# A change to a kernel

A Trainium2 kernel in Tile for eight cores. Each change is traced through the code before it is run; then its result is given, and at the end why.

## The inputs

From the reference program:

~~~python
D_MODEL = 2048
BATCH = 1
SEQ = 512
DEPTH = 1
PLE_DIM = 256
SG_HEADS = 4
SG_HEAD_DIM = 128
SG_WIDTH = SG_HEADS * SG_HEAD_DIM
SG_CHUNK = 128
SC_GROUPS = 4
SC_GROUP_DIM = 128
SC_WIDTH = SC_GROUPS * SC_GROUP_DIM
SC_KERNEL = 3
GDN_HEADS = 8
GDN_HEAD_DIM = 128
GDN_WIDTH = GDN_HEADS * GDN_HEAD_DIM
GDN_CONV = 4
GDN_CHUNK = 64
MIX_WIDTH = SG_WIDTH + SC_WIDTH + GDN_WIDTH
D_FF = 4 * D_MODEL
EPS = 1e-6
IN_SIZES = (2 * SG_WIDTH, 3 * SC_WIDTH, 3 * GDN_WIDTH, GDN_WIDTH, GDN_HEADS, GDN_HEADS)
IN_COLS = int(sum(IN_SIZES))
IN_SPLITS = [int(s) for s in np.cumsum(IN_SIZES)[:-1]]
kernel_name = "hybrid_sgu_shortconv_gdn_block"
_first_inputs = setup_float32
_narrow_inputs = setup_float32
~~~

The reference program's inputs, by name, type and shape, before any split over the cores:

~~~text
x: bfloat16 [1, 512, 2048]
p: bfloat16 [1, 1, 512, 256]
norm_mix: bfloat16 [1, 2048]
w_in: bfloat16 [1, 2048, 6672]
sg_ln_g: bfloat16 [1, 512]
sg_ln_b: bfloat16 [1, 512]
sg_w: bfloat16 [1, 4, 128, 128]
sg_b: bfloat16 [1, 4, 128]
sc_conv: bfloat16 [1, 3, 512]
gdn_conv: bfloat16 [1, 4, 3072]
gdn_a_log: bfloat16 [1, 8]
gdn_dt_bias: bfloat16 [1, 8]
gdn_norm: bfloat16 [1, 128]
out_norm_a: bfloat16 [1, 512]
out_norm_b: bfloat16 [1, 512]
w_o: bfloat16 [1, 2048, 2048]
norm_ffn: bfloat16 [1, 2048]
w_ff1: bfloat16 [1, 2048, 8192]
w_ff2: bfloat16 [1, 8192, 2048]
norm_ple: bfloat16 [1, 2048]
w_ple_gate: bfloat16 [1, 2048, 2048]
w_ple_proj: bfloat16 [1, 256, 2048]
norm_final: bfloat16 [2048]
~~~

## The kernel

This version passes the check below. Parts that the changes do not touch are left out, as marked.

~~~python
import math
from collections import deque
import numpy as np
import ml_dtypes
from concourse import mybir, bass
BF = mybir.dt.bfloat16
F32 = mybir.dt.float32
OP = mybir.AluOpType
AF = mybir.ActivationFunctionType
G8 = [list(range(8))]
ALL = ("core_a", "core_b", "hbm")
PAIR = ("core_a", "core_b")
EPS = 1e-6
def input_shard_spec():
    return {
        "sg_ln_g": (None, PAIR),
        "sg_ln_b": (None, PAIR),
        "sg_w": (None, PAIR, None, None),
        "sg_b": (None, PAIR, None),
        "sc_conv": (None, None, PAIR),
        "gdn_a_log": (None, ALL),
        "gdn_dt_bias": (None, ALL),
# ... lines 23 to 29 left out
R_SC, R_GN, R_OA, R_OB, R_SB, R_NF, R_PLE, R_B = 0, 3, 4, 5, 6, 7, 9, 25
def constants():
    i = np.arange(128)
    I, J = i[:, None], i[None, :]
# ... lines 34 to 44 left out
def kernel(tc, ins, outs):
    nc = tc.nc
    out = outs[0]
    PE, DV, AC, PO, SP = nc.tensor, nc.vector, nc.scalar, nc.gpsimd, nc.sync
# ... lines 49 to 52 left out
    with tc.sbuf_pool(name="big", bufs=1) as big, tc.sbuf_pool(name="sb", bufs=1) as sb, tc.psum_pool(name="ps", bufs=1) as pp:
        BANKS = {"A": (0, 2), "B": (2, 4), "C": (6, 2)}
        def bank(name, tag, dt=F32):
            first, n = BANKS[tag]
            return pp.tile([128, 512 if dt == F32 else 1024], dt, name=name, tag=tag, bufs=n, offset=first * 2048)
        def one_bank(name, i):
            return pp.tile([128, 512], F32, name=name, offset=i * 2048)
        def st(shape, dt, name, **kw):
            return sb.tile(shape, dt, name=name, **kw)
        def at(off, shape, name, dt=BF, **kw):
            return big.tile(shape, dt, name=name, offset=off, **kw)
        def after(waiter, earlier):
            tc.add_manual_dep(waiter.ins, earlier.ins.name, mybir.DependencyInfo(mybir.DependencyClass.Sync, mybir.DependencyReason.DATA), reason="paced load")
# ... lines 66 to 71 left out
        rrow = st([128, 514], BF, "rrow")
# ... lines 73 to 78 left out
        def keep_busy(n):
            for _ in range(n):
                PE.matmul(dumb[:], lhsT=dum[:, 0:128], rhs=dum[:], start=True, stop=True)
        with tc.manual_schedule(engines={mybir.EngineType.PE, mybir.EngineType.Activation, mybir.EngineType.DVE, mybir.EngineType.Pool}):
# ... lines 83 to 94 left out
            C = {n: cbt[:, j - 2, :] for j, n in enumerate(cn) if j >= 2}
# ... lines 96 to 98 left out
            def wload(off, col, n, name, dyn):
                t = at(off, [128, 16, n], name)
                SP.dma_start(out=t[:], in_=wbig[:, :, bass.ds(col + dyn * n, n)])
                return t
# ... lines 103 to 124 left out
            def load_ff1(i):
                return SP.dma_start(out=wf1[i][:], in_=ins["w_ff1"][0].rearrange("(k p) c -> p k c", p=128)[:, :, i * 256:(i + 1) * 256])
# ... lines 127 to 149 left out
            AC.activation(out=eal[:], in_=dtb[:, 1:2], func=AF.Exp)
            def rsq(o, i):
                PO.tensor_tensor(out=o, in0=i, in1=mhalf[:, 0:o.shape[-1]], op=OP.pow)
            def param_cols(prm, n, name, tag="A"):
                b = bank(name + "b", tag, BF)
                PE.transpose(b[:, 0:n], prm[:], ident[0:n, 0:n])
                t = st([128, n], F32, name)
                DV.tensor_copy(out=t[:], in_=b[:, 0:n])
                return t
# ... lines 159 to 177 left out
            def ab_mm(i):
                for k in range(16):
                    PE.matmul(ab[:, i * 16:i * 16 + 16], lhsT=xnT[:, k, 2 + i * 128:2 + i * 128 + 128], rhs=w_ab[:, k, :], start=(k == 0), stop=(k == 15))
# ... lines 181 to 197 left out
            def xh_copy(q):
                AC.copy(out=xh[:, q * 4:q * 4 + 4, :], in_=xnT[:, q * 4:q * 4 + 4, bass.ds(tha, 258)])
            xh_copy(0)
            xh_copy(1)
            def rows_diag(r, n):
                dd = at(147712, [128, 4, 128], "rsd", tag="rsd", bufs=2)
                for c in range(n):
                    DV.tensor_scalar(out=dd[:, c, :], in0=ident, scalar1=r[:, c:c + 1], scalar2=None, op0=OP.mult)
                return dd
            def rows_mm(dd, n, name, tag):
                w = bank(name + "rw", tag)
                for c in range(n):
                    PE.matmul(w[:, c * 128:(c + 1) * 128], lhsT=onesb[:], rhs=dd[:, c, :], start=True, stop=True)
                return w
            def sum_cols(sq, n, name, tag):
                b = bank(name + "ss", tag)
                for c in range(n):
                    PE.matmul(b[:, c:c + 1], lhsT=sq[:, c * 128:(c + 1) * 128], rhs=onesb[:, 0:1], start=True, stop=True)
                return b[:, 0:n]
# ... lines 217 to 235 left out
            owed = [0.0]
            def fill(us):
                owed[0] += us
                while todo and owed[0] > 0:
                    cost, f = todo.popleft()
                    owed[0] -= cost
                    f()
                if not todo:
                    owed[0] = 0.0
            def need(key):
                while key not in V:
                    fill(0.01 - owed[0])
            def later(cost, f):
                todo.append((cost, f))
            V = {}
            def mm_job(name, n_mm, cost, mm, tag="A"):
                def step(i):
                    def f():
                        if i == 0:
                            V[name] = bank(name, tag)
                        mm(V[name], i)
                    return f
                return [(cost, step(i)) for i in range(n_mm)]
            def proj_job(w, name):
                return mm_job(name, 16, 0.263, lambda b, k: PE.matmul(b[:], lhsT=w[:, k, :], rhs=xnT[:, k, 2:514], start=(k == 0), stop=(k == 15)))
            def silu2(y, name):
                th = at(143616, [128, 512], "th", tag="th", bufs=2)
                AC.activation(out=th[:], in_=y, func=AF.Tanh, scale=0.5)
                o = st([128, 512], BF, name)
                DV.scalar_tensor_tensor(out=o[:], in0=th[:], scalar=1.0, in1=y, op0=OP.add, op1=OP.mult)
                return o
            def pre_(name):
                pre = st([128, 515], BF, "pre", tag="pre", bufs=2)
                DV.memset(pre[:, 0:3], 0.0)
                DV.tensor_tensor(out=pre[:, 3:515], in0=V[name + "p"][:], in1=rrow[:, 2:514], op=OP.mult)
                V[name + "pre"] = pre
            def cv_(s, name):
                pre = V[name + "pre"]
                cv = bank(name + "cv", "A")
                for j in range(4):
                    PE.matmul(cv[:], lhsT=dgc[:, 4 * s + j, :], rhs=pre[:, j:j + 512], start=(j == 0), stop=(j == 3))
                V[name + "2"] = silu2(cv[:], name + "2")
            def sq_(name):
                sq = at(145664, [128, 512], "sq", tag="sq", bufs=2)
                AC.activation(out=sq[:], in_=V[name + "2"][:], func=AF.Square)
                V[name + "sq"] = sq
            def tok(src, name, tag):
                b = bank(name, tag, BF)
                for c in range(4):
                    PE.transpose(b[:, c * 128:(c + 1) * 128], src[:, c * 128:(c + 1) * 128], ident)
                return b[:, 0:512].rearrange("p (c d) -> p c d", c=4)
            def bc(col):
                return col.unsqueeze(2).broadcast_to([128, 4, 128])
            CH = [slice(c * 128, (c + 1) * 128) for c in range(4)]
# ... lines 290 to 299 left out
            def vt_():
                vt = tok(V["v2"], "vt", "C")
                DV.tensor_tensor(out=vk[:, :, 0:128], in0=vt, in1=bc(V["hbr"][:]), op=OP.mult)
                V["vt"] = vt
            def q_ss():
                b = sum_cols(V["qsq"][:], 4, "q", "C")
                bq = st([128, 4], F32, "bq")
                DV.tensor_scalar(out=bq[:], in0=b, scalar1=4 * EPS, scalar2=128 * EPS, op0=OP.add, op1=OP.mult)
                V["bq"] = bq
# ... lines 309 to 315 left out
            def own():
                rh = st([128, 258], BF, "rh")
                PO.tensor_copy(out=rh[:], in_=rrow[:, bass.ds(th_, 258)])
                rh2 = st([128, 258], BF, "rh2")
                PO.tensor_tensor(out=rh2[:], in0=rh[:], in1=rh[:], op=OP.mult)
                rxh = st([128, 2], F32, "rxh")
                PO.tensor_copy(out=rxh[:], in_=rx[:, bass.ds((pidp % 2) * 2, 2)])
                V.update(rh=rh, rh2=rh2, rxh=rxh)
            def uv_mm(b, i):
                n, k = i // 16, i % 16
                PE.matmul(b[:, n * 256:(n + 1) * 256], lhsT=xh[:, k, 2 + n * 128:2 + n * 128 + 128], rhs=wsg[:, k, :, :].rearrange("p a b -> p (a b)"), start=(k == 0), stop=(k == 15))
            def qk_():
                qn = V["q2"]
                qe = at(134400, [128, 512], "qe")
                PO.tensor_tensor(out=qe[:], in0=qn[:], in1=erow[:], op=OP.mult)
                V["qe"] = qe
                b = bank("qk", "C")
                for c in range(4):
                    PE.matmul(b[:, CH[c]], lhsT=V["k2"][:, CH[c]], rhs=qn[:, CH[c]], start=True, stop=True)
                qks = at(131328, [128, 512], "qks")
                AC.copy(out=qks[:], in_=b[:])
                b2 = bank("dec2", "C", BF)
                for c in range(4):
                    PE.transpose(b2[:, CH[c]], dec1[:, c, :], ident)
                intra = at(133376, [128, 512], "intra")
                DV.tensor_tensor(out=intra[:], in0=qks[:], in1=b2[:, 0:512], op=OP.mult)
                V["intra"] = intra
            ujob = mm_job("uv", 32, 0.132, uv_mm)
            todo.extend(ujob[0:2])
            later(0.1, q_ss)
            def params_b():
                V["pcB"] = param_cols(prmB, R_B, "pcB", "C")
                for j in range(3):
                    PO.tensor_scalar(out=dgc[:, 12 + j, :], in0=ident, scalar1=V["pcB"][:, R_SC + j:R_SC + j + 1], scalar2=None, op0=OP.mult)
                sgm = st([128, 128], BF, "sgm")
                PO.tensor_tensor(out=sgm[:], in0=sgw_raw[:], in1=C["tril"], op=OP.mult)
                V["sgm"] = sgm
            later(0.1, params_b)
            later(0.4, qk_)
            todo.extend(ujob[2:8])
            def z_():
                zs = st([128, 512], BF, "zs")
                DV.tensor_tensor(out=zs[:], in0=V["zb"][:], in1=rrow[:, 2:514], op=OP.mult)
                z2 = silu2(zs[:], "z2")
                zg = at(137472, [128, 512], "zg")
                DV.tensor_scalar(out=zg[:], in0=z2[:], scalar1=V["pcB"][:, R_GN:R_GN + 1], scalar2=0.5, op0=OP.mult, op1=OP.mult)
                V["zg"] = zg
            later(0, z_)
            todo.extend(ujob[8:32])
            def gelu_():
                uv = V["uv"]
                us = st([128, 512], BF, "us")
                for n in range(2):
                    AC.activation(out=us[:, n * 256:(n + 1) * 256], in_=uv[:, n * 256:(n + 1) * 256], func=AF.Copy, scale=V["rxh"][:, n:n + 1])
                x2 = at(157952, [128, 512], "x2")
                PO.tensor_tensor(out=x2[:], in0=us[:], in1=us[:], op=OP.mult)
                DV.tensor_scalar(out=x2[:], in0=x2[:], scalar1=0.044715, scalar2=1.0, op0=OP.mult, op1=OP.add)
                DV.tensor_tensor(out=x2[:], in0=x2[:], in1=us[:], op=OP.mult)
                gth = at(149760, [128, 512], "gth")
                AC.activation(out=gth[:], in_=x2[:], func=AF.Tanh, scale=math.sqrt(2 / math.pi))
                g2 = at(150784, [128, 2, 2, 128], "g2")
                DV.scalar_tensor_tensor(out=g2[:].rearrange("p a b c -> p (a b c)"), in0=gth[:], scalar=1.0, in1=us[:], op0=OP.add, op1=OP.mult)
                V["g2"] = g2
                V["vh"] = []
                for n in range(2):
                    bs = st([128, 6], F32, "bs", tag="bs", bufs=2)
                    DV.bn_stats(out=bs[:], in_=g2[:, n, 1, :])
                    mv = st([128, 2], F32, "mv", tag="mv", bufs=2)
                    DV.bn_aggr(out=mv[:], in_=bs[:])
                    rl = st([128, 1], F32, "rl", tag="rl", bufs=2)
                    DV.tensor_scalar(out=rl[:], in0=mv[:, 1:2], scalar1=4 * EPS, scalar2=None, op0=OP.add)
                    rsq(rl[:], rl[:])
                    vh = st([128, 128], BF, "vh", tag="vh", bufs=2)
                    DV.tensor_scalar(out=vh[:], in0=g2[:, n, 1, :], scalar1=mv[:, 0:1], scalar2=rl[:], op0=OP.subtract, op1=OP.mult)
                    DV.tensor_tensor(out=vh[:], in0=vh[:], in1=lnb[:, 0, :], op=OP.mult)
                    DV.tensor_tensor(out=vh[:], in0=vh[:], in1=lnb[:, 1, :], op=OP.add)
                    V["vh"].append(vh)
            def sc_mm(j):
                lo, n = (2, 256) if j == 0 else (0, 258)
                return mm_job("scp%d" % j, 16, 0.134, lambda b, k: PE.matmul(b[:, 0:n], lhsT=wsc[:, k, j, :], rhs=xh[:, k, lo:258], start=(k == 0), stop=(k == 15)))
            s1, s2, s0 = sc_mm(1), sc_mm(2), sc_mm(0)
            todo.extend(s1[0:2])
            later(0, gelu_)
            def sgf_():
                b = bank("sgwT", "C", BF)
                PE.transpose(b[:, 0:128], V["sgm"][:], ident)
                sgwT = st([128, 128], BF, "sgwT")
                DV.tensor_copy(out=sgwT[:], in_=b[:, 0:128])
                fb = bank("fb", "C")
                for n in range(2):
                    PE.matmul(fb[:, n * 128:(n + 1) * 128], lhsT=sgwT[:], rhs=V["vh"][n][:], start=True, stop=True)
                V["ya"] = []
                ssa = st([128, 2], F32, "ssa")
                for n in range(2):
                    ya = st([128, 128], BF, "ya", tag="ya", bufs=2)
                    DV.scalar_tensor_tensor(out=ya[:], in0=fb[:, n * 128:(n + 1) * 128], scalar=V["pcB"][:, R_SB:R_SB + 1], in1=V["g2"][:, n, 0, :], op0=OP.add, op1=OP.mult)
                    AC.activation(out=st([128, 512], BF, "jk", tag="jk")[:, 0:128], in_=ya[:], func=AF.Square, accum_out=ssa[:, n:n + 1])
                    V["ya"].append(ya)
                ra = st([128, 2], F32, "ra")
                DV.tensor_scalar(out=ra[:], in0=ssa[:], scalar1=1.0 / 128, scalar2=4 * EPS, op0=OP.mult, op1=OP.add)
                rsq(ra[:], ra[:])
                V["da"] = []
                for n in range(2):
                    da = st([128, 128], BF, "da", tag="da", bufs=2)
                    DV.tensor_scalar(out=da[:], in0=ident, scalar1=ra[:, n:n + 1], scalar2=None, op0=OP.mult)
                    V["da"].append(da)
            todo.extend(s1[2:16])
            todo.extend(s2[0:1])
            ysg = st([128, 256], BF, "ysg")
            ysc = st([128, 256], BF, "ysc")
            def yat_():
                b = bank("yaT", "C")
                for n in range(2):
                    PE.matmul(b[:, n * 128:(n + 1) * 128], lhsT=V["ya"][n][:], rhs=V["da"][n][:], start=True, stop=True)
                AC.activation(out=ysg[:], in_=b[:, 0:256], func=AF.Copy, scale=V["pcB"][:, R_OA:R_OA + 1])
            def sc1_():
                gcs_ = st([128, 258], BF, "gcs")
                DV.tensor_tensor(out=gcs_[:], in0=V["scp1"][:, 0:258], in1=V["rh2"][:], op=OP.mult)
                V["gcs"] = gcs_
            def sc2_():
                gm = st([128, 258], BF, "gm")
                DV.tensor_tensor(out=gm[:], in0=V["scp2"][:, 0:258], in1=V["gcs"][:], op=OP.mult)
                V["gm"] = gm
            def sccv_():
                gbs = st([128, 256], BF, "gbs")
                DV.tensor_tensor(out=gbs[:], in0=V["scp0"][:, 0:256], in1=V["rh"][:, 2:258], op=OP.mult)
                cv = bank("sccv", "A")
                for j in range(3):
                    PE.matmul(cv[:, 0:256], lhsT=dgc[:, 12 + j, :], rhs=V["gm"][:, j:j + 256], start=(j == 0), stop=(j == 2))
                yb = st([128, 256], BF, "yb")
                DV.tensor_tensor(out=yb[:], in0=cv[:, 0:256], in1=gbs[:], op=OP.mult)
                ybq = st([128, 256], BF, "ybq")
                AC.activation(out=ybq[:], in_=yb[:], func=AF.Square)
                V.update(yb=yb, ybq=ybq)
            later(0, sc1_)
            todo.extend(s2[1:16])
            later(0.2, sgf_)
            todo.extend(s0[0:1])
            later(0, sc2_)
            todo.extend(s0[1:16])
            later(0.14, yat_)
            later(0, lambda: send(2, ysg))
            later(0.4, sccv_)
            def y_ss():
                b = sum_cols(V["ybq"][:], 2, "y", "C")
                v = st([128, 2], F32, "yv")
                DV.tensor_scalar(out=v[:], in0=b, scalar1=1.0 / 128, scalar2=EPS, op0=OP.mult, op1=OP.add)
                rsq(v[:], v[:])
                V["ydd"] = rows_diag(v, 2)
            def y_out():
                w = rows_mm(V["ydd"], 2, "y", "C")
                DV.scalar_tensor_tensor(out=ysc[:], in0=V["yb"][:], scalar=V["pcB"][:, R_OB:R_OB + 1], in1=w[:, 0:256], op0=OP.mult, op1=OP.mult)
            later(0.8, y_ss)
            later(1.5, y_out)
            later(0, lambda: send(3, ysc))
            kjob = proj_job(wk, "kp")
            for _, f in kjob[0:8]:
                f()
            xr = rows_mm(rdx, 4, "x", "C")
            AC.copy(out=rrow[:, 2:514], in_=xr[:])
            bt = st([128, 4], F32, "bt")
            AC.activation(out=bt[:], in_=bv[:], func=AF.Tanh, scale=0.5)
            xh_copy(2)
            xh_copy(3)
            b = bank("prmGb", "B", BF)
            for s_ in range(3):
                PE.transpose(b[:, s_ * 4:s_ * 4 + 4], prmG[:, s_, :], ident[0:4, 0:4])
            pcG = st([128, 12], F32, "pcG")
            DV.tensor_copy(out=pcG[:], in_=b[:, 0:12])
            for j in (4, 5, 6, 7):
                DV.tensor_scalar(out=dgc[:, j, :], in0=ident, scalar1=pcG[:, j:j + 1], scalar2=None, op0=OP.mult)
            triu = at(158976, [128, 128], "triu", F32)
            DV.tensor_copy(out=triu[:], in_=C["triu"])
            for j in (8, 9, 10, 11, 0, 1, 2, 3):
                PO.tensor_scalar(out=dgc[:, j, :], in0=ident, scalar1=pcG[:, j:j + 1], scalar2=None, op0=OP.mult)
            for _, f in kjob[8:16]:
                f()
            gsm = bank("gsm", "C")
            PE.matmul(gsm[:, 0:4], lhsT=triu[:], rhs=gv[:], start=True, stop=True)
            PE.matmul(gsm[:, 4:8], lhsT=ones32[:], rhs=gv[:], start=True, stop=True)
            grow = bank("grow", "C")
            for c in range(4):
                PE.matmul(grow[:, CH[c]], lhsT=gv[:, c:c + 1].broadcast_to([128, 128]), rhs=triu[:], start=True, stop=True)
            pre_("k")
            gcol = st([128, 8], F32, "gcol")
# ... lines 501 to 503 left out
            for c in range(4):
                DV.scalar_tensor_tensor(out=d1[:, c, :], in0=grow[:, CH[c]], scalar=gcol[:, c:c + 1], in1=C["up"], op0=OP.subtract, op1=OP.add)
            own()
            cv_(1, "k")
# ... lines 508 to 526 left out
            UT = [None, None]
            def mask(e, s):
                e.tensor_tensor(out=nM[s][:], in0=negA[:], in1=C["m%d" % s].unsqueeze(1).broadcast_to([128, 4, 128]), op=OP.mult)
# ... lines 530 to 548 left out
            def scal_a():
                DV.tensor_tensor(out=gd[:], in0=gcol[:, 4:8], in1=gcol[:, 0:4], op=OP.subtract)
                AC.activation(out=egc[:, 0:8], in_=gcol[:], func=AF.Exp)
                AC.activation(out=egc[:, 8:12], in_=gd[:], func=AF.Exp)
                AC.activation(out=erow[:], in_=grow[:], func=AF.Exp)
            def scal_b():
                DV.tensor_tensor(out=bex[:], in0=beta[:], in1=egc[:, 0:4], op=OP.mult)
                DV.tensor_tensor(out=bex[:], in0=bex[:], in1=kr2[:], op=OP.mult)
                DV.scalar_tensor_tensor(out=hbr[:], in0=beta[:], scalar=0.5, in1=kr[:], op0=OP.mult, op1=OP.mult)
                V["hbr"] = hbr
            def kt_():
                V["kt"] = tok(k2_, "kt", "C")
            def kbe_():
                DV.tensor_tensor(out=vk[:, :, 128:256], in0=V["kt"], in1=bc(bex[:]), op=OP.mult)
            def ktail_():
                DV.tensor_tensor(out=ktail[:], in0=V["kt"], in1=bc(egc[:, 8:12]), op=OP.mult)
            extra = deque([scal_a, scal_b, kt_, kbe_, ktail_])
            Ws = [None, None]
            def half(name, i):
                return pp.tile([128, 512], F32, name=name, tag="inv%d" % i, bufs=1, offset=(2 + i) * 2048)
            def w_part(s, g):
                w = half("w%d%d" % (s, g), g)
                for c in range(2):
                    PE.matmul(w[:, CH[c]], lhsT=nM[s][:, 2 * g + c, :], rhs=ident if s == 0 else UT[g][:, 0, CH[c]], start=True, stop=True)
                if s:
                    Ws[g] = st([128, 256], BF, "W", tag="W%d" % g, bufs=2)
                DV.tensor_tensor(out=Ws[g][:] if s else UT[g][:, 0, :], in0=w[:, 0:256], in1=ident2, op=OP.add)
            def ut_part(s, g):
# ... lines 577 to 581 left out
                if s < 6:
                    t = half("t%d%d" % (s, g), 2 + g)
                    for c in range(2):
                        PE.matmul(t[:, CH[c]], lhsT=Ws[g][:, CH[c]], rhs=UT[g][:, 1, CH[c]], start=True, stop=True)
                    AC.copy(out=n_[:, 1, :], in_=t[:, 0:256])
                UT[g] = n_
            w_part(0, 0)
            w_part(0, 1)
            fill(0.5)
            for s in range(1, 7):
                w_part(s, 0)
                if s > 1:
                    ut_part(s - 1, 1)
                fill(0.6)
                ut_part(s, 0)
                w_part(s, 1)
                if extra:
                    extra.popleft()()
                fill(0.6)
            ut_part(6, 1)
            U = [UT[c // 2][:, 0, (c % 2) * 128:(c % 2) * 128 + 128] for c in range(4)]
            need("vt")
            sol = at(126208, [128, 4, 256], "sol")
            for c2 in range(2):
                b = bank("sol", "B")
                for c in range(2):
                    cc = c2 * 2 + c
                    PE.matmul(b[:, c * 256:(c + 1) * 256], lhsT=U[cc], rhs=vk[:, cc, :], start=True, stop=True)
                (DV.tensor_copy if c2 else AC.copy)(out=sol[:, c2 * 2:c2 * 2 + 2, :], in_=b[:].rearrange("p (c d) -> p c d", c=2))
            b = bank("kcdT", "B")
            for c in range(1, 4):
                PE.matmul(b[:, CH[c]], lhsT=vk[:, c, 128:256], rhs=U[c], start=True, stop=True)
            nkcdT = at(136448, [128, 512], "nkcdT")
            DV.tensor_scalar(out=nkcdT[:, 128:512], in0=b[:, 128:512], scalar1=-1.0, scalar2=None, op0=OP.mult)
            fill(0.4)
            yA = [at(102656 + 4096 * h, [128, 8, 256], "yA%d" % h) for h in range(4)]
            order = []
            ex = tc.collective(replica_groups=G8, shared_outs=[t[:] for t in yA], sems=4)
            xc = ex.__enter__()
            def send(j, src):
                xc.remote_dma_broadcast_einops(yA[j][:], src[:], remote_sem=xc.sems[j], repeat="R p f -> S p R f")
                order.append(j)
            S = [None] * 4
            ob = [None, None]
            vnew = st([128, 4, 128], BF, "vnew")
            need("intra")
            qe, intra = V["qe"], V["intra"]
            mn = at(135424, [128, 512], "mn")
            sb_ = [None] * 3
            def s_first(c):
                sb_[c] = bank("sb%d" % c, "B")
                PE.matmul(sb_[c][:, 0:128], lhsT=ktail[:, c, :], rhs=sol[:, c, 0:128], start=True, stop=(c == 0))
            def o_part(c):
                if c % 2 == 0:
                    ob[c // 2] = bank("ob%d" % c, "B")
                o_ = ob[c // 2][:, CH[c % 2]]
                if c:
                    PE.matmul(o_, lhsT=S[c][:], rhs=qe[:, CH[c]], start=True, stop=False)
                    PE.matmul(o_, lhsT=vnew[:, c, :], rhs=intra[:, CH[c]], start=False, stop=True)
                else:
                    PE.matmul(o_, lhsT=sol[:, 0, 0:128], rhs=intra[:, 0:128], start=True, stop=True)
            def v_part(c):
                vb = bank("vn%d" % c, "B")
                PE.matmul(vb[:, 0:128], lhsT=nkcdT[:, CH[c]], rhs=S[c][:], start=True, stop=True)
                DV.tensor_tensor(out=vnew[:, c, :], in0=vb[:, 0:128], in1=sol[:, c, 0:128], op=OP.add)
            def mn_part(c):
                b = bank("mn%d" % c, "B")
                PE.matmul(b[:, 0:128], lhsT=sol[:, c, 128:256], rhs=ktail[:, c, :], start=True, stop=True)
                AC.activation(out=mn[:, CH[c]], in_=b[:, 0:128], func=AF.Copy, scale=-1.0)
            def s_next(c):
                S[c + 1] = st([128, 128], BF, "S%d" % c)
                if c:
                    PE.matmul(sb_[c][:, 0:128], lhsT=mn[:, CH[c]], rhs=S[c][:], start=False, stop=True)
                    DV.scalar_tensor_tensor(out=S[c + 1][:], in0=S[c][:], scalar=egc[:, 4 + c:5 + c], in1=sb_[c][:, 0:128], op0=OP.mult, op1=OP.add)
                else:
                    DV.tensor_copy(out=S[1][:], in_=sb_[0][:, 0:128])
            yc = [None, None]
            def o_norm_a(h):
                need("zg")
                osq = st([128, 256], BF, "osq", tag="osq", bufs=2)
                AC.activation(out=osq[:], in_=ob[h][:, 0:256], func=AF.Square)
                V["osq%d" % h] = osq
                og = at(138496 + 512 * h, [128, 256], "og%d" % h)
                DV.tensor_tensor(out=og[:], in0=ob[h][:, 0:256], in1=V["zg"][:, h * 256:h * 256 + 256], op=OP.mult)
                V["og%d" % h] = og
            def o_norm_b(h):
                b = sum_cols(V["osq%d" % h][:], 2, "o%d" % h, "B")
                v = st([128, 2], F32, "ov", tag="ov", bufs=2)
                DV.scalar_tensor_tensor(out=v[:], in0=b, scalar=1.0 / 128, in1=V["bq"][:, 2 * h:2 * h + 2], op0=OP.mult, op1=OP.add)
                rsq(v[:], v[:])
                V["odd%d" % h] = rows_diag(v, 2)
            def o_norm_c(h):
                w = rows_mm(V["odd%d" % h], 2, "o%d" % h, "B")
                yc[h] = st([128, 256], BF, "yc%d" % h)
                DV.tensor_tensor(out=yc[h][:], in0=w[:, 0:256], in1=V["og%d" % h][:], op=OP.mult)
            s_first(0)
            s_next(0)
            mn_part(1)
            mn_part(2)
            s_first(1)
            fill(0.4)
            v_part(1)
            s_next(1)
            o_part(0)
            fill(0.4)
            o_part(1)
            fill(0.1)
            o_norm_a(0)
            v_part(2)
            s_first(2)
            s_next(2)
            fill(0.4)
            o_norm_b(0)
            o_part(2)
            fill(0.3)
            v_part(3)
            fill(0.4)
            o_part(3)
            o_norm_a(1)
            fill(0.3)
            o_norm_c(0)
            send(0, yc[0])
            o_norm_b(1)
            fill(1.4)
            o_norm_c(1)
            send(1, yc[1])
            fill(99.0)
            for j in order:
                xc.wait_inc(xc.sems[j], 16, acquire=[yA[j][:]])
            ex.__exit__(None, None, None)
            pcB = V["pcB"]
            hg = at(135424, [128, 2, 512], "hg")
            hr = at(137472, [128, 8, 2, 64], "hr")
            h2 = [bank("h2_%d" % c, "C") for c in range(2)]
            CT = [slice(0, 128), slice(128, 256)]
            for ct in range(2):
                PE.matmul(h2[ct][:], lhsT=rrow[:, 0:1].broadcast_to([128, 128]), rhs=wo[:, 0:2, :], start=True, stop=False)
                for i in range(4):
                    PE.matmul(h2[ct][:, CH[i]], lhsT=xown[:, i, CT[ct]], rhs=ident, start=False, stop=False)
            def wo_part(j, ct, last):
                if j < 2:
                    for k in range(8):
                        PE.matmul(h2[ct][:, j * 256:j * 256 + 256], lhsT=wo[:, 8 + k, CT[ct]], rhs=yA[j][:, k, :], start=False, stop=(last and k == 7))
                else:
                    for k in range(4):
                        PE.matmul(h2[ct][:], lhsT=wo[:, 4 * (j - 2) + k, CT[ct]], rhs=yA[j][:, 2 * k:2 * k + 2, :], start=False, stop=(last and k == 3))
            for j in order[:3]:
                for ct in range(2):
                    wo_part(j, ct, False)
            hA = [at(119040 + 8192 * c, [128, 8, 512], "hA%d" % c) for c in range(2)]
            hT = st([128, 16, 64], BF, "hT")
            with tc.collective(replica_groups=G8, shared_outs=[hA[0][:], hA[1][:], hT[:]], sems=3) as cc:
                for ct in range(2):
                    wo_part(order[3], ct, True)
                    AC.activation(out=hg[:, ct, :], in_=h2[ct][:], func=AF.Copy, scale=pcB[:, R_NF + ct:R_NF + ct + 1])
                    cc.remote_dma_broadcast_einops(hA[ct][:], hg[:, ct, :], remote_sem=cc.sems[ct], repeat="R p f -> S p R f")
                    DV.tensor_copy(out=hr[:, :, ct, :].rearrange("p s (h t) -> p h s t", h=2), in_=h2[ct][:].rearrange("p (h s t) -> p h s t", h=2, s=8))
                cc.remote_dma_broadcast_einops(hT[:].rearrange("p (r a) f -> p r a f", a=2), hr[:], remote_sem=cc.sems[2], rearrange="R p S a f -> S p R a f")
                for ct in range(2):
                    cc.wait_inc(cc.sems[ct], 16, acquire=[hA[ct][:]])
                cc.wait_inc(cc.sems[2], 16, acquire=[hT[:]])
            hid = at(135424, [128, 8, 512], "hid")
            def ff1_part(b, m, ct):
                first = None
                for r in range(8):
                    i_ = PE.matmul(b[:], lhsT=wf1[m // 2][:, 2 * r + ct, (m % 2) * 128:(m % 2) * 128 + 128], rhs=hA[ct][:, r, :], start=(ct == 0 and r == 0), stop=(ct == 1 and r == 7))
                    first = first or i_
                return first
            def ff1_end(b, m):
                r = st([128, 512], BF, "rl1", tag="rl1", bufs=2)
                AC.activation(out=r[:], in_=b[:], func=AF.Relu)
                DV.tensor_tensor(out=hid[:, m, :], in0=r[:], in1=r[:], op=OP.mult)
            wf2 = [at(4096 * k, [128, 2048], "wf2_%d" % k) for k in range(8)]
            wg = [at((32896 if k < 8 else 86272) + 4096 * (k % 8), [128, 2048], "wg%d" % k) for k in range(16)]
            wp = at(65792, [128, 2, 2048], "wp")
            def load_gate(k):
                after(SP.dma_start(out=wg[k][:], in_=ins["w_ple_gate"][0, k * 128:(k + 1) * 128, :]), firsts[0])
            dumb2 = one_bank("dumb2", 5)
            for _ in range(6):
                PE.matmul(dumb2[:], lhsT=wo[:, 0, 0:128], rhs=wo[:, 0:2, :], start=True, stop=True)
            fb1 = [one_bank("f1_%d" % m, m) for m in range(4)]
            firsts = [ff1_part(fb1[m], m, 0) for m in range(4)]
            after(load_ff1(2), firsts[0])
            after(load_ff1(3), firsts[0])
# ... lines 766 to 770 left out
            for m in range(4):
                ff1_part(fb1[m], m, 1)
                ff1_end(fb1[m], m)
            for k in range(8, 12):
                load_gate(k)
            hq = at(82176, [128, 16, 64], "hq")
            PO.tensor_tensor(out=hq[:], in0=hT[:], in1=hT[:], op=OP.mult)
            def f1_full(m):
                b = one_bank("f1_%d" % m, m - 4)
                ff1_part(b, m, 0)
                ff1_part(b, m, 1)
                ff1_end(b, m)
            b = one_bank("hss", 6)
            for k in range(16):
                PE.matmul(b[0:64, 0:1], lhsT=hq[:, k, :], rhs=onesb[:, 0:1], start=(k == 0), stop=(k == 15))
            rv = st([64, 1], F32, "rv")
            DV.tensor_scalar(out=rv[:], in0=b[0:64, 0:1], scalar1=1.0 / 2048, scalar2=EPS, op0=OP.mult, op1=OP.add)
            DV.reciprocal(out=rv[:], in_=rv[:])
            rdg = st([64, 64], F32, "rdg")
            DV.tensor_scalar(out=rdg[:], in0=ident[0:64, 0:64], scalar1=rv[:], scalar2=None, op0=OP.mult)
            f1_full(4)
            b = one_bank("r2b", 7)
            PE.matmul(b[:, 0:64], lhsT=ones32[0:64, :], rhs=rdg[:], start=True, stop=True)
            r2 = st([128, 64], F32, "r2")
            DV.tensor_copy(out=r2[:], in_=b[:, 0:64])
            b = pp.tile([128, 1024], BF, name="ptp", offset=6 * 2048)
            for k in range(2):
                PE.transpose(b[:, k * 64:(k + 1) * 64], pt[:, k * 128:(k + 1) * 128], ident[0:64, 0:64])
            pT = st([128, 2, 64], BF, "pT")
            DV.tensor_copy(out=pT[:].rearrange("p a b -> p (a b)"), in_=b[:, 0:128])
# ... lines 801 to 814 left out
            PIECES = [[(0, 8), (8, 8)], [(0, 6), (6, 6), (12, 2), (14, 2)]]
# ... lines 816 to 828 left out
            def ff2_tile(h, j):
                q = [i for i, (lo, n) in enumerate(PIECES[h]) if lo <= j < lo + n][0]
                lo, n = PIECES[h][q]
                b = pp.tile([128, 512], F32, name="f2", tag="f2", bufs=2, offset=0)
# ... lines 833 to 835 left out
                if j == lo + n - 1:
                    sem = cc.sems[2 * h + q]
                    cc.remote_dma_broadcast_einops(rcv[h][q][:], snd[h][q][:], remote_sem=sem, rearrange="R p S a f -> S p R a f")
                    cc.wait_inc(sem, 16, acquire=[rcv[h][q][:]])
            def sum_piece(h, q):
                lo, n = PIECES[h][q]
# ... lines 842 to 878 left out
            E_ = {}
            def ep_a(h):
                v = st([128, 1], F32, "r3h%d" % h)
                DV.tensor_scalar(out=v[:], in0=ss3[h][:, 0:1], scalar1=4.0 / 2048, scalar2=4 * EPS, op0=OP.mult, op1=OP.add)
                rsq(v[:], v[:])
                E_["r3h"] = v
            def ep_b(h):
                tg = st([128, 512], BF, "tg", tag="tg", bufs=2)
                AC.activation(out=tg[:], in_=gt[h][:], func=AF.Tanh, scale=E_["r3h"][:])
                DV.scalar_tensor_tensor(out=tg[:], in0=tg[:], scalar=1.0, in1=pj[:, h, :], op0=OP.add, op1=OP.mult)
                DV.tensor_tensor(out=h4[h][:], in0=ht[h][:], in1=tg[:], op=OP.add)
            def ep_c(h):
                s4 = st([128, 1], F32, "s4_%d" % h)
                AC.activation(out=st([128, 512], BF, "jk", tag="jk")[:], in_=h4[h][:], func=AF.Square, accum_out=s4[:])
                E_["s4"] = s4
# ... lines 894 to 900 left out
            def ep_e(h):
                DV.scalar_tensor_tensor(out=fo[:, h, :], in0=h4[h][:], scalar=E_["r4"][:], in1=nfb[:], op0=OP.mult, op1=OP.mult)
                sem = cc.sems[6 if h == 0 else 0]
                cc.remote_dma_broadcast_einops(fA[h][:], fo[:, h, :], remote_sem=sem, repeat="R p f -> S p R f")
                cc.wait_inc(sem, 16, acquire=[fA[h][:]])
            def ep_f(h):
                ov = out[0, h * 256:(h + 1) * 256, :].rearrange("(r t) (q c) -> q t r c", r=8, q=4)
                for q in range(4):
                    (SP if q % 2 == 0 or h == 0 else AC).dma_start(out=ov[q], in_=fA[h][q * 32:q * 32 + 32, :, :])
# ... lines 910 to 952 left out
~~~

## The check

Each version is built for the chip and then run in the instruction-level simulator with its race detector on. The run must end, and the outputs must be finite and agree with the reference within bounds. A version can fail by a data race, a semaphore race, a deadlock, NaN or inf, wrong values, a read of memory that it has not written, or a refusal by the build. The simulator fills memory that was never written with NaN and refuses most reads of bytes that still belong to an earlier tile. Tile gives a tile its slot at its first write; tiles of one tag take their slots in the order in which the code first writes them, while other ready work may be reordered; a deadlock over slots is found when the kernel is built.

## Change 1, to the kernel above

~~~diff
--- before.py
+++ after.py
@@ -351,8 +351,9 @@
                 PO.tensor_tensor(out=sgm[:], in0=sgw_raw[:], in1=C["tril"], op=OP.mult)
                 V["sgm"] = sgm
             later(0.1, params_b)
+            todo.extend(ujob[2:4])
             later(0.4, qk_)
-            todo.extend(ujob[2:8])
+            todo.extend(ujob[4:10])
             def z_():
                 zs = st([128, 512], BF, "zs")
                 DV.tensor_tensor(out=zs[:], in0=V["zb"][:], in1=rrow[:, 2:514], op=OP.mult)
@@ -361,73 +362,71 @@
                 DV.tensor_scalar(out=zg[:], in0=z2[:], scalar1=V["pcB"][:, R_GN:R_GN + 1], scalar2=0.5, op0=OP.mult, op1=OP.mult)
                 V["zg"] = zg
             later(0, z_)
-            todo.extend(ujob[8:32])
-            def gelu_():
+            todo.extend(ujob[10:20])
+            def sgw_t():
+                b = bank("sgwT", "C", BF)
+                PE.transpose(b[:, 0:128], V["sgm"][:], ident)
+                sgwT = st([128, 128], BF, "sgwT")
+                AC.copy(out=sgwT[:], in_=b[:, 0:128])
+                V["sgwT"] = sgwT
+            later(0.1, sgw_t)
+            todo.extend(ujob[20:32])
+            g2 = at(150784, [128, 2, 2, 128], "g2")
+            us = st([128, 512], BF, "us")
+            x2 = at(157952, [128, 512], "x2")
+            gth = at(149760, [128, 512], "gth")
+            mv = st([128, 2, 2], F32, "mv")
+            rl = st([128, 2], F32, "rl")
+            vh = st([128, 2, 128], BF, "vh")
+            ya = st([128, 2, 128], BF, "ya")
+            ra = st([128, 2], F32, "ra")
+            da = st([128, 2, 128], BF, "da")
+            ysg = st([128, 256], BF, "ysg")
+            ysc = st([128, 256], BF, "ysc")
+            def g_a():
                 uv = V["uv"]
-                us = st([128, 512], BF, "us")
                 for n in range(2):
                     AC.activation(out=us[:, n * 256:(n + 1) * 256], in_=uv[:, n * 256:(n + 1) * 256], func=AF.Copy, scale=V["rxh"][:, n:n + 1])
-                x2 = at(157952, [128, 512], "x2")
-                PO.tensor_tensor(out=x2[:], in0=us[:], in1=us[:], op=OP.mult)
+                DV.tensor_tensor(out=x2[:], in0=us[:], in1=us[:], op=OP.mult)
                 DV.tensor_scalar(out=x2[:], in0=x2[:], scalar1=0.044715, scalar2=1.0, op0=OP.mult, op1=OP.add)
                 DV.tensor_tensor(out=x2[:], in0=x2[:], in1=us[:], op=OP.mult)
-                gth = at(149760, [128, 512], "gth")
                 AC.activation(out=gth[:], in_=x2[:], func=AF.Tanh, scale=math.sqrt(2 / math.pi))
-                g2 = at(150784, [128, 2, 2, 128], "g2")
+            def g_b():
                 DV.scalar_tensor_tensor(out=g2[:].rearrange("p a b c -> p (a b c)"), in0=gth[:], scalar=1.0, in1=us[:], op0=OP.add, op1=OP.mult)
-                V["g2"] = g2
-                V["vh"] = []
                 for n in range(2):
                     bs = st([128, 6], F32, "bs", tag="bs", bufs=2)
                     DV.bn_stats(out=bs[:], in_=g2[:, n, 1, :])
-                    mv = st([128, 2], F32, "mv", tag="mv", bufs=2)
-                    DV.bn_aggr(out=mv[:], in_=bs[:])
-                    rl = st([128, 1], F32, "rl", tag="rl", bufs=2)
-                    DV.tensor_scalar(out=rl[:], in0=mv[:, 1:2], scalar1=4 * EPS, scalar2=None, op0=OP.add)
-                    rsq(rl[:], rl[:])
-                    vh = st([128, 128], BF, "vh", tag="vh", bufs=2)
-                    DV.tensor_scalar(out=vh[:], in0=g2[:, n, 1, :], scalar1=mv[:, 0:1], scalar2=rl[:], op0=OP.subtract, op1=OP.mult)
-                    DV.tensor_tensor(out=vh[:], in0=vh[:], in1=lnb[:, 0, :], op=OP.mult)
-                    DV.tensor_tensor(out=vh[:], in0=vh[:], in1=lnb[:, 1, :], op=OP.add)
-                    V["vh"].append(vh)
+                    DV.bn_aggr(out=mv[:, n, :], in_=bs[:])
+                DV.tensor_scalar(out=rl[:], in0=mv[:, :, 1], scalar1=4 * EPS, scalar2=None, op0=OP.add)
+                rsq(rl[:], rl[:])
+            def g_c():
+                for n in range(2):
+                    DV.tensor_scalar(out=vh[:, n, :], in0=g2[:, n, 1, :], scalar1=mv[:, n, 0:1], scalar2=rl[:, n:n + 1], op0=OP.subtract, op1=OP.mult)
+                for j, op in ((0, OP.mult), (1, OP.add)):
+                    DV.tensor_tensor(out=vh[:], in0=vh[:], in1=lnb[:, j, :].unsqueeze(1).broadcast_to([128, 2, 128]), op=op)
+            def g_d():
+                fb = bank("fb", "C")
+                for n in range(2):
+                    PE.matmul(fb[:, n * 128:(n + 1) * 128], lhsT=V["sgwT"][:], rhs=vh[:, n, :], start=True, stop=True)
+                ssa = st([128, 2], F32, "ssa")
+                for n in range(2):
+                    DV.scalar_tensor_tensor(out=ya[:, n, :], in0=fb[:, n * 128:(n + 1) * 128], scalar=V["pcB"][:, R_SB:R_SB + 1], in1=g2[:, n, 0, :], op0=OP.add, op1=OP.mult)
+                    AC.activation(out=st([128, 512], BF, "jk", tag="jk")[:, 0:128], in_=ya[:, n, :], func=AF.Square, accum_out=ssa[:, n:n + 1])
+                V["ssa"] = ssa
+            def g_e():
+                DV.tensor_scalar(out=ra[:], in0=V["ssa"][:], scalar1=1.0 / 128, scalar2=4 * EPS, op0=OP.mult, op1=OP.add)
+                rsq(ra[:], ra[:])
+            def g_f():
+                for n in range(2):
+                    DV.tensor_scalar(out=da[:, n, :], in0=ident, scalar1=ra[:, n:n + 1], scalar2=None, op0=OP.mult)
+                b = bank("yaT", "C")
+                for n in range(2):
+                    PE.matmul(b[:, n * 128:(n + 1) * 128], lhsT=ya[:, n, :], rhs=da[:, n, :], start=True, stop=True)
+                AC.activation(out=ysg[:], in_=b[:, 0:256], func=AF.Copy, scale=V["pcB"][:, R_OA:R_OA + 1])
+                send(2, ysg)
             def sc_mm(j):
                 lo, n = (2, 256) if j == 0 else (0, 258)
                 return mm_job("scp%d" % j, 16, 0.134, lambda b, k: PE.matmul(b[:, 0:n], lhsT=wsc[:, k, j, :], rhs=xh[:, k, lo:258], start=(k == 0), stop=(k == 15)))
-            s1, s2, s0 = sc_mm(1), sc_mm(2), sc_mm(0)
-            todo.extend(s1[0:2])
-            later(0, gelu_)
-            def sgf_():
-                b = bank("sgwT", "C", BF)
-                PE.transpose(b[:, 0:128], V["sgm"][:], ident)
-                sgwT = st([128, 128], BF, "sgwT")
-                DV.tensor_copy(out=sgwT[:], in_=b[:, 0:128])
-                fb = bank("fb", "C")
-                for n in range(2):
-                    PE.matmul(fb[:, n * 128:(n + 1) * 128], lhsT=sgwT[:], rhs=V["vh"][n][:], start=True, stop=True)
-                V["ya"] = []
-                ssa = st([128, 2], F32, "ssa")
-                for n in range(2):
-                    ya = st([128, 128], BF, "ya", tag="ya", bufs=2)
-                    DV.scalar_tensor_tensor(out=ya[:], in0=fb[:, n * 128:(n + 1) * 128], scalar=V["pcB"][:, R_SB:R_SB + 1], in1=V["g2"][:, n, 0, :], op0=OP.add, op1=OP.mult)
-                    AC.activation(out=st([128, 512], BF, "jk", tag="jk")[:, 0:128], in_=ya[:], func=AF.Square, accum_out=ssa[:, n:n + 1])
-                    V["ya"].append(ya)
-                ra = st([128, 2], F32, "ra")
-                DV.tensor_scalar(out=ra[:], in0=ssa[:], scalar1=1.0 / 128, scalar2=4 * EPS, op0=OP.mult, op1=OP.add)
-                rsq(ra[:], ra[:])
-                V["da"] = []
-                for n in range(2):
-                    da = st([128, 128], BF, "da", tag="da", bufs=2)
-                    DV.tensor_scalar(out=da[:], in0=ident, scalar1=ra[:, n:n + 1], scalar2=None, op0=OP.mult)
-                    V["da"].append(da)
-            todo.extend(s1[2:16])
-            todo.extend(s2[0:1])
-            ysg = st([128, 256], BF, "ysg")
-            ysc = st([128, 256], BF, "ysc")
-            def yat_():
-                b = bank("yaT", "C")
-                for n in range(2):
-                    PE.matmul(b[:, n * 128:(n + 1) * 128], lhsT=V["ya"][n][:], rhs=V["da"][n][:], start=True, stop=True)
-                AC.activation(out=ysg[:], in_=b[:, 0:256], func=AF.Copy, scale=V["pcB"][:, R_OA:R_OA + 1])
             def sc1_():
                 gcs_ = st([128, 258], BF, "gcs")
                 DV.tensor_tensor(out=gcs_[:], in0=V["scp1"][:, 0:258], in1=V["rh2"][:], op=OP.mult)
@@ -436,25 +435,35 @@
                 gm = st([128, 258], BF, "gm")
                 DV.tensor_tensor(out=gm[:], in0=V["scp2"][:, 0:258], in1=V["gcs"][:], op=OP.mult)
                 V["gm"] = gm
-            def sccv_():
+            def sc0_():
                 gbs = st([128, 256], BF, "gbs")
                 DV.tensor_tensor(out=gbs[:], in0=V["scp0"][:, 0:256], in1=V["rh"][:, 2:258], op=OP.mult)
+                V["gbs"] = gbs
+            def sccv_():
                 cv = bank("sccv", "A")
                 for j in range(3):
                     PE.matmul(cv[:, 0:256], lhsT=dgc[:, 12 + j, :], rhs=V["gm"][:, j:j + 256], start=(j == 0), stop=(j == 2))
+                sc0_()
                 yb = st([128, 256], BF, "yb")
-                DV.tensor_tensor(out=yb[:], in0=cv[:, 0:256], in1=gbs[:], op=OP.mult)
+                DV.tensor_tensor(out=yb[:], in0=cv[:, 0:256], in1=V["gbs"][:], op=OP.mult)
                 ybq = st([128, 256], BF, "ybq")
                 AC.activation(out=ybq[:], in_=yb[:], func=AF.Square)
                 V.update(yb=yb, ybq=ybq)
+            s1, s2, s0 = sc_mm(1), sc_mm(2), sc_mm(0)
+            todo.extend(s1[0:2])
+            later(0, g_a)
+            todo.extend(s1[2:16])
+            todo.extend(s2[0:2])
+            later(0, g_b)
             later(0, sc1_)
-            todo.extend(s2[1:16])
-            later(0.2, sgf_)
-            todo.extend(s0[0:1])
+            todo.extend(s2[2:16])
+            later(0, g_c)
+            todo.extend(s0[0:2])
             later(0, sc2_)
-            todo.extend(s0[1:16])
-            later(0.14, yat_)
-            later(0, lambda: send(2, ysg))
+            todo.extend(s0[2:6])
+            later(0.1, g_d)
+            todo.extend(s0[6:16])
+            later(0, g_e)
             later(0.4, sccv_)
             def y_ss():
                 b = sum_cols(V["ybq"][:], 2, "y", "C")
@@ -465,9 +474,7 @@
             def y_out():
                 w = rows_mm(V["ydd"], 2, "y", "C")
                 DV.scalar_tensor_tensor(out=ysc[:], in0=V["yb"][:], scalar=V["pcB"][:, R_OB:R_OB + 1], in1=w[:, 0:256], op0=OP.mult, op1=OP.mult)
-            later(0.8, y_ss)
-            later(1.5, y_out)
-            later(0, lambda: send(3, ysc))
+                send(3, ysc)
             kjob = proj_job(wk, "kp")
             for _, f in kjob[0:8]:
                 f()
@@ -615,17 +622,14 @@
             DV.tensor_scalar(out=nkcdT[:, 128:512], in0=b[:, 128:512], scalar1=-1.0, scalar2=None, op0=OP.mult)
             fill(0.4)
             yA = [at(102656 + 4096 * h, [128, 8, 256], "yA%d" % h) for h in range(4)]
-            order = []
             ex = tc.collective(replica_groups=G8, shared_outs=[t[:] for t in yA], sems=4)
             xc = ex.__enter__()
             def send(j, src):
                 xc.remote_dma_broadcast_einops(yA[j][:], src[:], remote_sem=xc.sems[j], repeat="R p f -> S p R f")
-                order.append(j)
+                xc.wait_inc(xc.sems[j], 16, acquire=[yA[j][:]])
             S = [None] * 4
             ob = [None, None]
             vnew = st([128, 4, 128], BF, "vnew")
-            need("intra")
-            qe, intra = V["qe"], V["intra"]
             mn = at(135424, [128, 512], "mn")
             sb_ = [None] * 3
             def s_first(c):
@@ -657,7 +661,6 @@
                     DV.tensor_copy(out=S[1][:], in_=sb_[0][:, 0:128])
             yc = [None, None]
             def o_norm_a(h):
-                need("zg")
                 osq = st([128, 256], BF, "osq", tag="osq", bufs=2)
                 AC.activation(out=osq[:], in_=ob[h][:, 0:256], func=AF.Square)
                 V["osq%d" % h] = osq
@@ -674,50 +677,48 @@
                 w = rows_mm(V["odd%d" % h], 2, "o%d" % h, "B")
                 yc[h] = st([128, 256], BF, "yc%d" % h)
                 DV.tensor_tensor(out=yc[h][:], in0=w[:, 0:256], in1=V["og%d" % h][:], op=OP.mult)
+            F = 0.55
             s_first(0)
             s_next(0)
             mn_part(1)
             mn_part(2)
             s_first(1)
-            fill(0.4)
+            s_first(2)
+            fill(F)
+            s_next(1)
             v_part(1)
-            s_next(1)
+            fill(F)
+            s_next(2)
+            v_part(2)
+            fill(F)
+            v_part(3)
+            fill(F)
+            need("intra")
+            qe, intra = V["qe"], V["intra"]
             o_part(0)
-            fill(0.4)
             o_part(1)
-            fill(0.1)
+            fill(F)
+            need("zg")
             o_norm_a(0)
-            v_part(2)
-            s_first(2)
-            s_next(2)
-            fill(0.4)
+            o_part(2)
+            o_part(3)
+            fill(F)
+            o_norm_a(1)
             o_norm_b(0)
-            o_part(2)
-            fill(0.3)
-            v_part(3)
-            fill(0.4)
-            o_part(3)
-            o_norm_a(1)
-            fill(0.3)
+            fill(F)
+            o_norm_b(1)
+            fill(2 * F)
             o_norm_c(0)
             send(0, yc[0])
-            o_norm_b(1)
-            fill(1.4)
+            fill(F)
             o_norm_c(1)
             send(1, yc[1])
             fill(99.0)
-            for j in order:
-                xc.wait_inc(xc.sems[j], 16, acquire=[yA[j][:]])
-            ex.__exit__(None, None, None)
             pcB = V["pcB"]
             hg = at(135424, [128, 2, 512], "hg")
             hr = at(137472, [128, 8, 2, 64], "hr")
-            h2 = [bank("h2_%d" % c, "C") for c in range(2)]
+            h2 = [bank("h2_%d" % c, "A") for c in range(2)]
             CT = [slice(0, 128), slice(128, 256)]
-            for ct in range(2):
-                PE.matmul(h2[ct][:], lhsT=rrow[:, 0:1].broadcast_to([128, 128]), rhs=wo[:, 0:2, :], start=True, stop=False)
-                for i in range(4):
-                    PE.matmul(h2[ct][:, CH[i]], lhsT=xown[:, i, CT[ct]], rhs=ident, start=False, stop=False)
             def wo_part(j, ct, last):
                 if j < 2:
                     for k in range(8):
@@ -725,14 +726,25 @@
                 else:
                     for k in range(4):
                         PE.matmul(h2[ct][:], lhsT=wo[:, 4 * (j - 2) + k, CT[ct]], rhs=yA[j][:, 2 * k:2 * k + 2, :], start=False, stop=(last and k == 3))
-            for j in order[:3]:
+            def wo_both(j):
                 for ct in range(2):
                     wo_part(j, ct, False)
+            for ct in range(2):
+                PE.matmul(h2[ct][:], lhsT=rrow[:, 0:1].broadcast_to([128, 128]), rhs=wo[:, 0:2, :], start=True, stop=False)
+                for i in range(4):
+                    PE.matmul(h2[ct][:, CH[i]], lhsT=xown[:, i, CT[ct]], rhs=ident, start=False, stop=False)
+            g_f()
+            y_ss()
+            wo_both(0)
+            y_out()
+            ex.__exit__(None, None, None)
+            wo_both(1)
+            wo_both(2)
             hA = [at(119040 + 8192 * c, [128, 8, 512], "hA%d" % c) for c in range(2)]
             hT = st([128, 16, 64], BF, "hT")
             with tc.collective(replica_groups=G8, shared_outs=[hA[0][:], hA[1][:], hT[:]], sems=3) as cc:
                 for ct in range(2):
-                    wo_part(order[3], ct, True)
+                    wo_part(3, ct, True)
                     AC.activation(out=hg[:, ct, :], in_=h2[ct][:], func=AF.Copy, scale=pcB[:, R_NF + ct:R_NF + ct + 1])
                     cc.remote_dma_broadcast_einops(hA[ct][:], hg[:, ct, :], remote_sem=cc.sems[ct], repeat="R p f -> S p R f")
                     DV.tensor_copy(out=hr[:, :, ct, :].rearrange("p s (h t) -> p h s t", h=2), in_=h2[ct][:].rearrange("p (h s t) -> p h s t", h=2, s=8))
@@ -756,10 +768,10 @@
             wp = at(65792, [128, 2, 2048], "wp")
             def load_gate(k):
                 after(SP.dma_start(out=wg[k][:], in_=ins["w_ple_gate"][0, k * 128:(k + 1) * 128, :]), firsts[0])
-            dumb2 = one_bank("dumb2", 5)
+            dumb2 = one_bank("dumb2", 6)
             for _ in range(6):
                 PE.matmul(dumb2[:], lhsT=wo[:, 0, 0:128], rhs=wo[:, 0:2, :], start=True, stop=True)
-            fb1 = [one_bank("f1_%d" % m, m) for m in range(4)]
+            fb1 = [one_bank("f1_%d" % m, m + 2) for m in range(4)]
             firsts = [ff1_part(fb1[m], m, 0) for m in range(4)]
             after(load_ff1(2), firsts[0])
             after(load_ff1(3), firsts[0])
~~~

### Trace

1. The diff in order.
 - `ujob` is cut 0:2, 2:4, 4:10, 10:20, 20:32, with `qk_` two slices later.
 - `sgw_t` is split out (bank tag C, AC copy).
 - `gelu_`, `sgf_` and `yat_` become `g_a` to `g_f`. Their tiles are declared once, with pairs merged (`mv`, `rl`, `vh`, `ya`, `da`).
 - `sc0_` moves after the `sccv` matmuls, and the `sc` jobs are re-sliced.
 - `y_ss` and `y_out` leave `todo`.
 - `send` waits at once, and `order` goes.
 - The state scan is reordered, and the `need` calls come later.
 - `h2` moves from tag C to A.
 - `g_f`, `y_ss` and `y_out` are called after `fill(99.0)`, with `wo_both(0)` before `ex.__exit__`.
 - `dumb2` goes to bank 6, and `fb1` to banks 2 to 5.

2. Job slices. `ujob` has 32 steps and the cuts cover 0..31 once. s1 is cut 0:2, 2:16; s2 is cut 0:2, 2:16; s0 is cut 0:2, 2:6, 6:16. All 16 steps of each run in order, so each group gets one start at k=0 and one stop at k=15.

3. Tag A has two banks (0, 1). Is a reader queued behind the writer that needs its slot?
 - `z_` reads `zb` before `scp1` begins.
 - `scp1` begins beside `uv`. `g_a` reads `uv` before `s2[0]` allocates `scp2`.
 - `sc1_` reads `scp1` after `s2[0:2]` and before `s0[0]` allocates `scp0`.
 - `sc2_` reads `scp2` after `s0[0:2]` and before `sccv`.
 - `sccv_` now writes `cv` before `sc0_` reads `scp0`. `cv` takes the slot of `scp2`, which `sc2_` has read, while `scp0` keeps its own.
 - `h2_0` and `h2_1` then take the slots of `scp0` and `sccv`, both read on DV inside `sccv_`, which `fill(99.0)` has drained.
 Every release precedes the next first write, so no cycle arises.

4. Tag C (banks 6, 7): `sgwT`, `fb`, `yaT`, `yss`, `yrw`. Each is read inside the function that writes it: AC copy, DV `ya`, AC `ysg`, DV `v`, DV `ysc`. `qk` is copied by AC before `dec2` is transposed. With `h2` gone from C, both banks are free for `yaT`, `yss` and `yrw` while `h2` accumulates. Had `h2` stayed, the tag would have been full; the move to A closes that.

5. Tag B has four banks (2 to 5). Order of first writes: sb0, mn1, mn2, sb1, sb2, vn1, vn2, vn3, ob0, ob2, o0ss, o1ss, o0rw, o1rw.
 - sb2 likely takes the slot of sb0, read by `s_next(0)`.
 - vn3 takes that of sb1, read by `s_next(1)`. ob0 takes that of vn1, read by `v_part(1)`, and ob2 that of sb2, read by `s_next(2)`.
 - o0rw takes that of ob0, read by `o_norm_a(0)`. o1rw takes that of ob2, read by `o_norm_a(1)`.
 sb1 and sb2 are open accumulation groups at once. The Trainium skill's PSUM page says a `first_mm` clears only its own 2 KiB bank over the quadrants written; these are different banks, so neither loses its partial sum.

6. Scan dependencies. `s_next(1)` uses S[1], mn1 and sb1; `v_part(1)` uses S[1]. `s_next(2)` makes S[3] from S[2]; `v_part(2)` uses S[2], `v_part(3)` S[3]. `o_part(1..3)` use vnew 1..3, all written. `qe, intra` are assigned in the enclosing scope after `need("intra")` and before `o_part(0)`, so the closure finds them. `need("zg")` precedes `o_norm_a(0)`. `bq` comes from `q_ss`, queued before `qk_`, so `need("intra")` has run it.

7. Tag `rsd` has two buffers. `o_norm_b(0)` and `o_norm_b(1)` now both precede `o_norm_c(0)`, so both slots are held across `fill(2 * F)`. Can a third user run inside that fill? The printed third user is `y_ss`; it has left `todo` and runs after `fill(99.0)`, after both `o_norm_c` reads. `osq` and `ov` also have two buffers for exactly two uses.

8. Merged tiles. `mv` [128,2,2] is filled by two `bn_aggr` calls on `mv[:, n, :]` before `mv[:, :, 1]` is read as [128,2], matching `rl`. `rsq` on width 2 reads `mhalf[:, 0:2]`, the width `ra` used before. `mv[:, n, 0:1]` and `rl[:, n:n + 1]` are both F32 [128,1] scalars. `lnb[:, j, :].unsqueeze(1).broadcast_to([128, 2, 128])` matches `vh`, and the multiply precedes the add. Scaling x2 on DV instead of PO is ordinary SBUF work. `sgm` is written in `params_b`, earlier in the queue than `sgw_t`, and `V["sgwT"]` is set before `g_d`. `V["ssa"]` has both columns written before `g_e`. Bytes stay about equal: `vh` at 512 replaces two of 256, likewise `ya` and `da`.

9. Offsets. `gth` 149760..150784, `g2` 150784..151808 and `x2` 157952..158976 stay where they were, and a slot is given at first write, so declaring earlier changes nothing. `hr` 137472..139520 overlies `zg`, `og0` and `og1`; their last readers (`o_norm_a`, `o_norm_c`) come before its first write.

10. Collective. Each `send(j)` broadcasts and then waits for 16 on its own `sems[j]`; four semaphores, one send each, so no wait can be met by another slot's increments. Could early waiting lock the cores against each other? Every core runs the same order 0, 1, 2, 3 and sends j before waiting j. Whichever queue holds wait 0, send 0 depends only on earlier work.
 - PE reaches the `yaT` and `yss` matmuls before `wo_both(0)` needs yA[0]; `ysg` for send 2 needs no yA.
 - If Pool holds wait 2, the `rsq` of `y_ss` is merely late, since peers' send 2 never needs it.
 - `yrw` follows `wo_both(0)`, which needs only sends 0.
 No cycle forms. `ff2_tile` shows the same send-then-wait inside an open collective, and `ep_f` reads an acquired shared output after such a wait.

11. Exit and reuse. All four waits precede `ex.__exit__`; yA[1..3] are read after their `acquire`. The `hA` collective opens after that, as before.

12. `h2` accumulation. The first matmul over 512 columns has start=True, the later ones False. Parts 0, 1, 2 use stop False. Part 3 covers the full 512 columns and stops at k=3. All of `wo` and yA is summed once.

13. Later banks. `dumb2` in bank 6 follows `yrw` or another read C tile, and `hss` follows it in the same PE queue. `fb1` sits in 2..5 after the B tiles were read. f1_4 and f1_5 in banks 0, 1 follow `h2`, read by AC (`hg`) and DV (`hr`). f1_6 and f1_7 in 2, 3 follow f1_0 and f1_1, read in `ff1_end`. `f2` in banks 0, 1 comes after. Lines 766 to 770 and 801 to 814 are left out, so any bank use there is not judged; f1_2 and f1_3 are read by `ff1_end` before the latter.

14. Weighing. No fault follows from the printed lines. The riskiest new access is `h2` in banks 0 and 1 across `g_f`, `y_ss` and `y_out`; it is closed by `sc0_` and the `yb` read in `sccv_`, drained by `fill(99.0)`, and by those helpers using tag C. The next is `rsd`, closed by taking `y_ss` out of the queue. The forecast is a pass, with residual doubt over the left-out lines.

Verdict before the run: it passes the check (chance of passing: 80 in 100).

### Result

The version passed the check.

## Why change 1 passed

A near version read memory that it had not written, or went out of bounds:

~~~text
concourse.bass_interp.WorkerFailure: Worker process crashed during simulation: 8 (exit code 1)
Worker 8 raised RuntimeError: Attempt to read data for sbuf tensor yA0_838 (id: 135) accessed memory that's uninitialized
~~~

From that version to this one:

~~~diff
--- before.py
+++ after.py
@@ -623,10 +623,9 @@
             fill(0.4)
             yA = [at(102656 + 4096 * h, [128, 8, 256], "yA%d" % h) for h in range(4)]
-            order = []
             ex = tc.collective(replica_groups=G8, shared_outs=[t[:] for t in yA], sems=4)
             xc = ex.__enter__()
             def send(j, src):
                 xc.remote_dma_broadcast_einops(yA[j][:], src[:], remote_sem=xc.sems[j], repeat="R p f -> S p R f")
-                order.append(j)
+                xc.wait_inc(xc.sems[j], 16, acquire=[yA[j][:]])
             S = [None] * 4
             ob = [None, None]
@@ -739,6 +738,4 @@
             wo_both(0)
             y_out()
-            for j in order:
-                xc.wait_inc(xc.sems[j], 16, acquire=[yA[j][:]])
             ex.__exit__(None, None, None)
             wo_both(1)
~~~

The change could most easily have broken at `wo_both(0)`. It now runs before `y_out()` and `ex.__exit__`, so PE reads `yA[0]` while the collective is still open. That buffer is filled only by the eight cores' pushes. What orders the read is the line now inside `send`: `xc.wait_inc(xc.sems[j], 16, acquire=[yA[j][:]])`. By default this line only declares the count, executes nothing and holds no engine, and reads and writes of the acquired buffer that come later in the code wait for it. It therefore has to stand before the first read of `yA[0]`. `send(0, yc[0])` does stand before it.

The near version kept the waits in `for j in order:` after `wo_both(0)` and `y_out()`. The matmuls on `yA[0]` came before the declaration, so nothing held them for the count. Its message names `yA0` as uninitialized. The three differing places are exactly `order`, the wait in `send`, and that late loop.

Because the wait executes nothing, declaring it right after each send holds no engine; the reads of `yA[j]` wait. `g_f`, `y_ss` and `y_out` read no `yA`. The matmuls of `y_out` do stand behind `wo_both(0)` in PE's order, so send 3 follows the arrival of `yA[0]`; that arrival needs only the cores' sends 0, which come earlier on every core, so no cycle forms. `h2` on tag A leaves both C banks to `yaT`, `yss` and `yrw`.

On a chip. No chip run of this version is shown, and a pass in the simulator leaves that open.

The trace in hindsight. The forecast was right. Steps 10 and 11 decided it: the acquire in `send` precedes `wo_both(0)`, and the other three precede their reads. Step 10's cases of a queue that "holds wait 0" and "If Pool holds wait 2" are false: by default `wait_inc` executes nothing and holds no engine; later accesses to `yA[j]` wait. Its no-cycle result stands. Two small slips changed nothing: step 1 puts `qk_` two slices later, but it moves behind one slice of two steps, and step 8 calls the work moved from PO to DV scaling, but it is the square of `us`. Step 14 is false in calling `h2` "the riskiest new access": that is PE's read of `yA[0]` before the exit, as the near run shows. The slot recounts in steps 3 and 4 and the two `rsd` buffers in step 7 agree with the code. Step 13 rested partly on left-out lines. The pass settles its doubt about later banks for the simulator only.

To carry over. When a read of a collective's shared buffer is moved ahead of the exit, check that the `wait_inc` whose `acquire=` names that buffer stands earlier in the code than the read, since only accesses after it wait for the count.
